# A change to a kernel

A Trainium2 kernel in raw Bass. Each change is traced through the code before it is run; then its result is given, and at the end why.

## The inputs

From the reference program:

~~~python
D_MODEL = 1024
BATCH = 1
SEQ = 1024
DEPTH = 1
DEC_BATCH = 8
DEC_SEQ = 8
PAST_LEN = 8192
PAGE_SIZE = 128
RW_HEAD = 64
RW_HEADS = D_MODEL // 128
RW_DIM = RW_HEADS * RW_HEAD
RW_DECAY_LORA = 64
RW_A_LORA = 64
RW_GATE_LORA = 128
RW_LN_EPS = 64e-5
RW_COLS = 3 * RW_DIM + RW_DECAY_LORA + RW_A_LORA + RW_GATE_LORA
SSM_DIM = D_MODEL
SSM_HEAD = 64
SSM_HEADS = SSM_DIM // SSM_HEAD
SSM_GROUPS = 2
SSM_STATE = 128
SSM_CONV = 4
SSM_CHUNK = 128
SSM_CONV_DIM = SSM_DIM + 2 * SSM_GROUPS * SSM_STATE
SSM_COLS = SSM_DIM + SSM_CONV_DIM + SSM_HEADS
GATE_COLS = 2 * D_MODEL
IN_COLS = RW_COLS + SSM_COLS + GATE_COLS
PEER_HEADS = 8
PEER_NKEYS = 128
PEER_EXPERTS = PEER_NKEYS * PEER_NKEYS
PEER_TOPK = 16
PEER_DKEY = 256
PEER_BLOCK = 128
NORM_EPS = 1e-6
kernel_name = 'rwkv7_mamba2_peer_hybrid_step'
~~~

The reference program's inputs, by name, type and shape:

~~~text
x_prompt: float32 [1, 1024, 1024]
x_sample: float32 [8, 8, 1024]
c_prompt: float32 [1, 1024]
c_sample: float32 [8, 1024]
state_shift: float32 [1, 8, 1024]
state_wkv: float32 [1, 8, 8, 64, 64]
state_conv: float32 [1, 8, 3, 1536]
state_ssm: float32 [1, 8, 16, 64, 128]
w_ada: float32 [1, 1024, 6144]
b_ada: float32 [1, 6144]
norm1_g: float32 [1, 1024]
w_in: float32 [1, 1024, 6416]
rw_mu: float32 [1, 1792]
rw_w0: float32 [1, 512]
rw_w2: float32 [1, 64, 512]
rw_a0: float32 [1, 512]
rw_a2: float32 [1, 64, 512]
rw_g2: float32 [1, 128, 512]
rw_k_k: float32 [1, 512]
rw_k_a: float32 [1, 512]
rw_r_k: float32 [1, 8, 64]
rw_ln_w: float32 [1, 512]
rw_ln_b: float32 [1, 512]
ssm_conv_w: float32 [1, 4, 1536]
ssm_conv_b: float32 [1, 1536]
ssm_dt_bias: float32 [1, 16]
ssm_A_log: float32 [1, 16]
ssm_D: float32 [1, 16]
ssm_norm_w: float32 [1, 1024]
w_pa: float32 [1, 512, 1024]
w_pb: float32 [1, 1024, 1024]
w_out: float32 [1, 1024, 1024]
norm2_g: float32 [1, 1024]
peer_wq: float32 [1, 1024, 2048]
peer_keys: float32 [1, 8, 2, 128, 128]
peer_u: float32 [1, 16384, 1024]
peer_v: float32 [1, 16384, 1024]
final_g: float32 [1024]
w_ada_f: float32 [1024, 2048]
b_ada_f: float32 [2048]
~~~

## The kernel

This version passes the check below. Parts that the changes do not touch are left out, as marked.

~~~python
from contextlib import ExitStack
import numpy as np
import concourse.bass as bass
from concourse import mybir
F32 = mybir.dt.float32
F32R = mybir.dt.float32r
I32 = mybir.dt.int32
U32 = mybir.dt.uint32
ALU = mybir.AluOpType
ACT = mybir.ActivationFunctionType
AX = mybir.AxisListType
P = 128
D = 1024
KC = D // P
SEQ = 1024
NSEQ, DSEQ = 8, 8
T = SEQ + NSEQ * DSEQ
TX = 1 + SEQ + NSEQ * (DSEQ + 1)
TXE = TX + TX % 2
NCOND = 1 + NSEQ
RH, RD = 8, 64
RDIM = RH * RD
NPAIR = RDIM // P
SH, SD, SG, SN = 16, 64, 2, 128
# ... lines 25 to 31 left out
CL = 64
NCH = SEQ // CL
SL = 128
# ... lines 35 to 40 left out
PCOLS = {}
_at = 0
for _name, _n in (("b_ada", 64), ("norm1_g", 8), ("norm2_g", 8), ("final_g", 8), ("mu_lora", 2),
                  ("conv_w", 48), ("conv_b", 12), ("ssm_norm_w", 8), ("ln_w", 4), ("ln_b", 4)):
    PCOLS[_name] = slice(_at, _at + _n)
    _at += _n
NPAR = _at
RWP_MU, RWP_W0, RWP_A0, RWP_KK, RWP_KA, RWP_RK = 0, 3, 4, 5, 6, 7
SH1, SC1, GT1, SH2, SC2, GT2, SHF, SCF = (8 * i for i in range(8))
ROW = 4 * P + D
ROW_V = 2 * P
ROW_RUNS = ((0, ROW_V + D), (P, ROW_V + D), (ROW_V, ROW_V + D + P), (ROW_V, ROW))
# ... lines 53 to 58 stand in the diff
    def __init__(self, sem, *steps, lead=1):
        self.sem, self.steps, self.n, self.lead = sem, list(steps), len(steps), lead
        assert len(set(steps)) == len(steps), steps
        self.next = 0
    def inc(self, step):
        assert self.steps[self.next % self.n] == step, (self.steps[self.next % self.n], step)
        self.next += 1
        return self.sem, 1
    def done(self, step, rounds=0):
        return rounds * self.n + self.steps.index(step) + 1
    def credit(self, eng):
        eng.sem_inc(self.sem, self.n * self.lead)
    def now(self, step, r):
        return r * self.n + (self.n * self.lead + self.steps.index(step) + 1)
    def before(self, step, r):
        return self.earlier(step, 1, r)
    def earlier(self, step, m, r):
# ... lines 76 to 81 stand in the diff
    return ap.rearrange("p a b -> p (a b)")
def banked(ps):
    return flat(ps[:, :, :])[:, BANKED_AT:BANKED_AT + T]
class Core:
    def __init__(self, nc, ctx, io):
        self.nc, self.ctx, self.io, self.sems, self.old = nc, ctx, io, [], []
    def sem(self, name):
        self.sems.append(self.nc.alloc_semaphore(name=name))
        return self.sems[-1]
# ... lines 91 to 94 left out
        self.nc.clear_and_free_semaphores(self.old)
        self.old = []
    def twin(self, name, shape, at=None):
        if at is None:
            at = self.nc.sbuf_base - 4 * int(np.prod(shape[1:]))
# ... lines 100 to 107 stand in the diff
    return k.nc.vector.scalar_tensor_tensor(out=k.mod[:, at:at + 8, :], in0=k.mod[:, at:at + 8, :], scalar=1.0,
                                            in1=bc(k.par[:, PCOLS[g]].unsqueeze(2), [P, 8, NCOND]),
                                            op0=ALU.add, op1=ALU.mult)
def phase_start(k, pj, low_at):
# ... lines 112 to 114 left out
    with ExitStack() as ctx:
        sb = lambda n, s, dt=F32: ctx.enter_context(nc.sbuf_tensor(n, s, dt))
        cT = k.cT
        ce = sb("ce", [P, KC, NCOND])
# ... lines 119 to 122 left out
        sq = nc.alloc_sbuf_tensor_at("norm1_sq", [P, 2, T], dtype=F32, offset=low_at)
        total = nc.alloc_sbuf_tensor_at("norm1_sq_sum", [P, T], dtype=F32, offset=low_at + 8 * T)
        rstd = sb("norm1_rstd", [P, T])
        ps = [ctx.enter_context(nc.psum_tensor(f"ada_ps{i}", [P, 512], F32)) for i in range(2)]
# ... lines 127 to 137 left out
        s_silu = k.sem("cond_silu_step")
# ... lines 139 to 144 left out
        s_sq = k.sem("norm1_square_done")
        s_add = k.sem("norm1_square_added")
        s_sum = k.sem("norm1_summed")
        s_r = k.sem("norm1_rstd_step")
# ... lines 149 to 155 left out
        with nc.Block() as block:
# ... lines 157 to 176 left out
            def _(act):
                act.wait_ge(s_c, 16)
                nc.scalar.activation(ce[:, :, :], cT[:, :, :], ACT.Exp, scale=-1.0).then_inc(s_exp, 1)
# ... lines 180 to 206 left out
            def _(pool):
# ... lines 208 to 214 left out
                nc.gpsimd.affine_select(out=k.ident[:, :], in_=k.ident[:, :], compare_op=ALU.not_equal, fill=1.0,
                                        base=0, pattern=[[-1, P]], channel_multiplier=1).then_inc(s_const, 1)
# ... lines 217 to 325 left out
CONV_IN = PADP + SEQ + NSEQ * (PADP + DSEQ)
# ... lines 327 to 335 left out
        self.whole, self.size, self.at = whole, size, 0
# ... lines 337 to 345 left out
class Projection:
    def __init__(self, k, ctx, xh, xl):
        nc = k.nc
        self.k, self.xh, self.xl = k, xh, xl
        sb = lambda n, s, dt=F32: ctx.enter_context(nc.sbuf_tensor(n, s, dt))
# ... lines 351 to 355 left out
        self.ps = ctx.enter_context(nc.psum_tensor("in_ps", [P, 5, 512], F32))
# ... lines 357 to 378 left out
        def at(part):
            a, b = EXT_CHUNKS[part]
            return self.ps[0:cols, 4, 256 * parity:256 * parity + b - a] if part == 2 else self.ps[0:cols, 2 * parity + part, 0:b - a]
# ... lines 382 to 443 left out
def phase_inputs(k, pj):
    nc, io = k.nc, k.io
    with ExitStack() as ctx:
        keep = ctx.enter_context(nc.sbuf_tensor("pre_keep", [P, T], F32))
        rp = ctx.enter_context(nc.sbuf_tensor("rwp_rp", [P, NPAIR * 8], F32))
        lw = ctx.enter_context(nc.sbuf_tensor("rwp_lw", [P, NPAIR, 2, P], F32))
        SIZE = 3 * TX + 13 * T
        arena = ctx.enter_context(nc.sbuf_tensor("pre_arena", [P, SIZE], F32))
        c_ = Slices(arena, SIZE)
        e, acc, sg = ([c_.take(P, CONV_IN) for i in range(2)] for n in range(3))
# ... lines 454 to 456 left out
        dx = c_.take(SH, TX)
        dkeep, dtx, ex, sq, poly = (c_.take(SH, T) for n in range(5))
        rec = dx[:, 0:T]
        rows = c_.take(SH, 3, T)
# ... lines 461 to 464 left out
        linv, lprev, cs, kk, rn, t1, kp, gate = (r_.take(P, T) for n in range(8))
        sw, a, lam = (x[:, i, 0:T] for i in range(3))
        bonus = cs
# ... lines 468 to 483 left out
        cw, cb = k.par[:, PCOLS["conv_w"]], k.par[:, PCOLS["conv_b"]]
# ... lines 485 to 490 left out
        PE = Progress(k.sem("rwp_pe"), "gate", "zw", "za", "norm", "bonus")
        AC = Progress(k.sem("rwp_act"), "gate", "sw", "a", "lam", "linv", "lprev", "ln", "rn")
        DV = Progress(k.sem("rwp_dve"), "sub", "mix", "kkr", "sq", "cs", "csx", "norm_floor", "am", "kp", "kk",
                      "b", "rk", "ends", "outs", "bonus")
# ... lines 495 to 505 left out
                        sp.wait_ge(CD.sem, CD.now("silu", m - 2))
# ... lines 507 to 568 left out
                def product(lhsT, rhs, step):
                    for a0, b0 in TOK_CHUNKS_BANKED:
                        mm = nc.tensor.matmul(pa[:, a0:b0], lhsT, rhs[:, a0:b0], start=True, stop=True)
                    mm.then_inc(*PE.inc(step))
# ... lines 573 to 577 left out
                            pe.wait_ge(DV.sem, DV.before("bonus", r))
                            product(lw[:, r, 1, :], lora[:, 1, :], "gate")
                        elif j == 1:
                            pe.wait_ge(AC.sem, AC.now("gate", r))
# ... lines 582 to 587 left out
                            pe.wait_ge(DV.sem, DV.now("sq", r))
# ... lines 589 to 619 left out
                        act.wait_ge(CD.sem, CD.before("silu", 2 * r))
# ... lines 621 to 629 left out
                        act.wait_ge(CD.sem, CD.now("silu", m))
# ... lines 631 to 655 left out
                    act.wait_ge(DV.sem, DV.before("bonus", r))
# ... lines 657 to 662 left out
                    act.wait_ge(PE.sem, PE.now("gate", r))
# ... lines 664 to 680 left out
                    act.wait_ge(AC.sem, AC.now("ln", r))
                    ac.activation(rn, rn, ACT.Exp, scale=-0.5).then_inc(*AC.inc("rn"))
                    evac(4)
                    act.wait_ge(AC.sem, AC.now("gate", r))
# ... lines 685 to 690 left out
                    act.wait_ge(DV.sem, DV.now("bonus", r))
# ... lines 692 to 742 left out
                        dve.wait_ge(CA.sem, CA.now("sigmoid", m))
                        s_ = sg[h][:, 0:CONV_OUT]
                        v.tensor_tensor(s_, a_, s_, ALU.mult).then_inc(*CD.inc("silu"))
# ... lines 746 to 764 left out
                    v.tensor_tensor(rn, kk, kk, ALU.mult).then_inc(*DV.inc("sq"))
# ... lines 766 to 769 left out
                    dve.wait_ge(PE.sem, PE.now("norm", r))
# ... lines 771 to 793 left out
                    dve.wait_ge(PE.sem, PE.now("bonus", r))
                    v.tensor_tensor(bonus, pa[:, 0:T], q[:, 2, :], ALU.mult).then_inc(*DV.inc("bonus"))
def halves():
    return slice(0, 64), slice(64, 128)
# ... lines 798 to 810 left out
    for rows in halves():
# ... lines 812 to 848 left out
    def __init__(self, k, ctx, tag, h, other=None):
        sb = lambda n, s: ctx.enter_context(k.nc.sbuf_tensor(f"{tag}_{n}{h}", s, F32))
# ... lines 851 to 858 left out
    nc, PE, AC, DV, h = k.nc, b.PE, b.AC, b.DV, ch.h
    ps = b.ps
    heads = [(p_, rows) for p_ in range(NPAIR) for rows in halves()]
# ... lines 862 to 867 left out
    for p_, rows in heads:
# ... lines 869 to 874 left out
    for p_, rows in heads:
        mm = nc.tensor.matmul(four(BANK_M)[rows, p_, :], in5[rows, KA, p_, :], in5[rows, BT, p_, :], start=True, stop=True)
# ... lines 877 to 880 left out
        for p_, rows in heads:
# ... lines 882 to 890 left out
        for p_, rows in heads:
# ... lines 892 to 895 left out
        for p_, rows in heads:
# ... lines 897 to 902 left out
    nc, PE, AC, h = k.nc, b.PE, b.AC, ch.h
# ... lines 904 to 913 left out
    v, PE, DV, h = k.nc.vector, b.PE, b.DV, ch.h
# ... lines 915 to 940 left out
        part = lambda ap: ap[:, :, needed]
# ... lines 942 to 950 left out
    def __init__(self, k, ctx, tag, levels, chunks, after_pe, after_act, after_dve, sets=1):
        sb = lambda n, s: ctx.enter_context(k.nc.sbuf_tensor(f"{tag}_{n}", s, F32))
# ... lines 953 to 956 left out
        self.ps = ctx.enter_context(k.nc.psum_tensor(f"{tag}_ps", [P, 8, 512], F32))
        each = lambda steps: [f"{s}_{h}" for h in chunks for s in steps]
        self.PE = Progress(k.sem(f"{tag}_pe"), *in_turn_steps(chunks, ["mt", "m", "tok"], [["mx"], ["xmx"]], levels), *each(after_pe))
        self.AC = Progress(k.sem(f"{tag}_act"), *in_turn_steps(chunks, ["tok"], [["mx"]], levels), *each(after_act))
        self.DV = Progress(k.sem(f"{tag}_dve"), *inverse_steps(chunks, levels), *each(after_dve))
class RwSampleBuffers:
    def __init__(self, k, ctx, b, chunk, levels):
        self.chunk, self.ps, self.rhs, self.u = chunk, b.ps, b.rhs, b.u
        after = lambda *steps: [f"{s}_0" for s in steps]
        self.PE = Progress(k.sem("rws_pe"), *in_turn_steps((0,), ["mt", "m", "tok"], [["mx"], ["xmx"]], levels),
                           *after("rhs", "u", "y", "s"))
        self.AC = Progress(k.sem("rws_act"), *in_turn_steps((0,), ["tok"], [["mx"]], levels), *after("u", "y"))
        self.DV = Progress(k.sem("rws_dve"), *inverse_steps((0,), levels),
                           *after("rhs", "umask", "s_add", "s"))
# ... lines 971 to 976 left out
        self.k, self.in5, self.S = k, right("in", [P, 5, NPAIR, CL]), right("state", [P, NSEQ, NPAIR, CL])
# ... lines 978 to 986 left out
        self.inx = [right(f"in{i}", [P, NXBC, SL]) for i in range(3)]
        self.rows = [right(f"rows{i}", [SH, 3, SL]) for i in range(2)]
        self.csb = [csb0, right("cs_all1", [P, SH, SL])]
# ... lines 990 to 996 left out
        rows = self.k.io["ssd_rows"]
# ... lines 998 to 1001 left out
        for q, part in enumerate(halves()):
            eng.dma_start(self.d[part, :], bc(self.k.io["ssm_D"][q:q + 1, :], [64, KC])).then_inc(self.k.s_d, 16)
def phase_rw_prompt(k, rws, ssd):
    nc, io = k.nc, k.io
    BANK_Y, BANK_S, BANK_MOD = 0, 1, 2
    with ExitStack() as ctx:
        b = RwBuffers(k, ctx, "rwc", LEVELS, (0, 1), [], [], [], sets=2)
        PE, AC, DV = b.PE, b.AC, b.DV
# ... lines 1010 to 1013 left out
        sb = lambda n, s: ctx.enter_context(nc.sbuf_tensor(f"rwc_{n}", s, F32))
        in5 = [k.first_chunk] + [sb(f"in{i}", [P, 5, NPAIR, CL]) for i in range(1, 4)]
        S = sb("state", [P, NPAIR, CL])
# ... lines 1017 to 1029 left out
        heads = [(p_, rows) for p_ in range(NPAIR) for rows in halves()]
# ... lines 1031 to 1048 left out
        with nc.Block() as block:
# ... lines 1050 to 1266 left out
            def _(dve):
# ... lines 1268 to 1294 left out
                def sample_inputs_masked():
                    dve.wait_ge(rws.s_in, 32)
                    n = 2 * NPAIR // KR_PIECES
                    src = rws.in5[:, 0:2, :, :].rearrange("p q a t -> p (q a) t").unsqueeze(2)
# ... lines 1299 to 1332 left out
def phase_ssd_prompt(k, ssd, smp, ob, d, z):
    nc, io = k.nc, k.io
    with ExitStack() as ctx:
        sb = lambda n, s: ctx.enter_context(nc.sbuf_tensor(f"sp_{n}", s, F32))
        two = lambda n, s: [sb(f"{n}{i}", s) for i in range(2)]
        inx, rows, csb, s_x, s_in = ssd.inx, ssd.rows, ssd.csb, ssd.s_x, ssd.s_in
        col = two("col", [P, 3, SH])
        cb = two("cb", [P, SG, SL])
        btok = two("btok", [P, SG, SN])
        xt = two("xt", [P, SH, SD])
        xd = two("xd", [P, SH, SD])
        w = two("w", [P, SH, SL])
        ce = two("ce", [P, SH, SL])
        end = two("end", [P, SH])
        S = sb("state", [P, SH, SD])
        ps = ctx.enter_context(nc.psum_tensor("sp_ps", [P, 8, 512], F32))
        cview = ps[:, 0, 0:3 * SH].rearrange("p (q h) -> p q h", q=3)
        bcv = ps[:, 1, :].rearrange("p (i g m) -> p i g m", i=2, g=SG)
        xv = ps[:, 2:4, :].rearrange("p a b -> p (a b)").rearrange("p (h m) -> p h m", h=SH)
        yv = ps[:, 4:6, :].rearrange("p a b -> p (a b)").rearrange("p (a l) -> p a l", a=KC)
# ... lines 1353 to 1360 left out
        with nc.Block() as block:
# ... lines 1362 to 1365 left out
                        sp.wait_ge(DB.sem, DB.done("skip", c - 3))
                    ssd.load_x(sp, c)
                    sp.wait_ge(PF.sem, PF.done("col", c - 2))
# ... lines 1369 to 1424 left out
                        act.wait_ge(DF.sem, DF.done("xd", c - 2))
                    a.activation(ce[h][:, :, :], csb[h][:, :, :], ACT.Exp).then_inc(*AF.inc("excs"))
                    act.wait_ge(PF.sem, PF.done("col", c))
                    a.activation(col[h][:, 0:2, :], cview[:, 0:2, :], ACT.Copy)
                    a.activation(col[h][:, 2, :], cview[:, 2, :], ACT.Exp).then_inc(*AF.inc("col"))
                    act.wait_ge(PF.sem, PF.done("bc", c))
                    a.activation(btok[h][:, :, :], bcv[:, 1, :, :], ACT.Copy).then_inc(*AF.inc("btok"))
                    act.wait_ge(AF.sem, AF.done("col", c))
# ... lines 1433 to 1438 left out
            def _(dve):
                v = nc.vector
                def front(c):
                    h = c % 2
                    dve.wait_ge(AF.sem, AF.done("btok", c))
                    v.tensor_tensor(cb[h][:, :, :], bcv[:, 0, :, :], bc(k.ssd_mask[:, :].unsqueeze(1), [P, SG, SL]),
                                    ALU.mult).then_inc(*DF.inc("cb"))
# ... lines 1446 to 1448 left out
                    v.tensor_tensor(xt[h][:, :, :], xv, bc(col[h][:, 0, :].unsqueeze(2), [P, SH, SD]), ALU.mult).then_inc(*DF.inc("x"))
                    dve.wait_ge(DF.sem, DF.done("x", c))
                    v.tensor_tensor(xd[h][:, :, :], xt[h][:, :, :], bc(col[h][:, 2, :].unsqueeze(2), [P, SH, SD]), ALU.mult).then_inc(*DF.inc("xd"))
                    v.tensor_copy(end[h][:, :], ce[h][:, :, SL - 1]).then_inc(*DF.inc("end"))
                    dve.wait_ge(DF.sem, DF.done("end", c))
                    for g in range(SG):
                        hh = slice(8 * g, 8 * g + 8)
                        last = v.tensor_tensor(ce[h][:, hh, :], ce[h][:, hh, :], bc(inx[c % 3][:, 10 + g:11 + g, :], [P, 8, SL]), ALU.mult)
                    last.then_inc(*DF.inc("ce"))
                    dve.wait_ge(AF.sem, AF.done("dec", c))
                    for g in range(SG):
                        hh = slice(8 * g, 8 * g + 8)
                        last = v.tensor_tensor(w[h][:, hh, :], w[h][:, hh, :], bc(cb[h][:, g:g + 1, :], [P, 8, SL]), ALU.mult)
                    last.then_inc(*DF.inc("w"))
                def back(c):
# ... lines 1464 to 1468 left out
                    last.then_inc(*DB.inc("skip"))
                    v.tensor_tensor(S[:, :, :], S[:, :, :], bc(end[h][:, :].unsqueeze(2), [P, SH, SD]), ALU.mult).then_inc(*DB.inc("decay"))
# ... lines 1471 to 1476 left out
                v.memset(S[:, :, :], 0.0).then_inc(s_S, 1)
# ... lines 1478 to 1490 left out
class SsdSampleInput:
    def __init__(self, k):
        L = NSEQ * DSEQ
        self.k = k
        self.inx, self.rows = k.lasting("ss_in", [P, NXBC, L]), k.lasting("ss_rows", [SH, 3, L])
        self.csb = k.lasting("ss_cs_all", [P, SH, L])
        self.s_in = k.sem("ss_in_loaded")
    def load(self, eng):
        io = self.k.io
        eng.dma_start(self.inx[:, :, :], io["xbc"][:, :, SEQ:T].rearrange("a p t -> p a t")).then_inc(self.s_in, 16)
        eng.dma_start(self.rows[:, :, :], io["ssd_rows"][:, :, SEQ:T]).then_inc(self.s_in, 16)
        one_row = io["ssd_rows"][:, 1:2, SEQ:T].rearrange("h o t -> o h t")
        eng.dma_start(self.csb[:, :, :], bc(one_row, [P, SH, NSEQ * DSEQ])).then_inc(self.s_in, 16)
# ... lines 1504 to 1512 left out
def rw_post_load(k, eng, p_, y, gate, bonus):
    h = p_ % 2
    eng.dma_start(y[h][:, :].rearrange("p (c t) -> p c t", t=CL),
                  k.io["rw_y"][:, :, p_, :].rearrange("c p t -> p c t")).then_inc(k.s_rw_in[h], 16)
    eng.dma_start(gate[h][:, :], k.io["rw_gate"][p_]).then_inc(k.s_rw_in[h], 16)
    eng.dma_start(bonus[h][:, :], k.io["rw_bonus"][p_]).then_inc(k.s_rw_in[h], 16)
def phase_ssd_samples_and_post(k, smp, oa, ob, d, z, mw):
# ... lines 1520 to 1525 stand in the diff
        y, gate, bonus = ([sb(f"{n}{i}", [P, T]) for i in range(2)] for n in ("y", "gate", "bonus"))
        S = sb("state", [P, NSEQ, SH, SD])
        col = sb("col", [P, 3, SH])
        cb = sb("cb", [P, SG, L])
        btok = sb("btok", [P, SG, SN])
# ... lines 1531 to 1549 stand in the diff
        s_sm = k.sem("ss_state_matmul")
        s_dec = k.sem("ss_state_decayed")
# ... lines 1552 to 1569 stand in the diff
            def _(sp):
                rw_post_load(k, sp, 0, y, gate, bonus)
                sp.dma_start(S[:, :, :, :].rearrange("p s h m -> p s (h m)"), io["ssmT"].rearrange("s n m -> n s m")).then_inc(s_S, 16)
# ... lines 1573 to 1579 stand in the diff
                    sp.dma_start(io["ssm_out"][1 + s0:3 + s0].rearrange("s n m -> n s m"),
                                 S[:, s0:s0 + 2, :, :].rearrange("p s h m -> p s (h m)")).then_inc(s_out, 16)
# ... lines 1582 to 1616 stand in the diff
                        for i, o_ in out:
                            nc.tensor.matmul(o_, xt[0:L, i, :], w[0:L, i, :], start=True, stop=False)
                        for s in range(NSEQ):
                            t = slice(DSEQ * s, DSEQ * s + DSEQ)
                            for i, o_ in out:
                                mm = nc.tensor.matmul(o_[:, t], S[:, s, i, :], ce[:, i, t], start=False, stop=s == NSEQ - 1)
                    return mm
# ... lines 1624 to 1633 left out
                for i in range(3):
                    mm = nc.tensor.matmul(cview[0:L, i, :], rows[:, i, :], k.ident[0:SH, 0:SH], start=True, stop=True)
                mm.then_inc(*PE.inc("col"))
                for g in range(SG):
                    nc.tensor.matmul(bcv[0:L, 0, g, 0:L], inx[:, 8 + g, :], inx[:, 10 + g, :], start=True, stop=True)
                    mm = nc.tensor.transpose(bcv[0:L, 1, g, :], inx[:, 8 + g, :], k.ident[:, :])
                mm.then_inc(*PE.inc("bc"))
# ... lines 1641 to 1713 stand in the diff
                a.activation(col[0:L, 0:2, :], cview[0:L, 0:2, :], ACT.Copy)
# ... lines 1715 to 1786 stand in the diff
                    for g in range(SG):
                        n = 2 * s + g
# ... lines 1789 to 1847 stand in the diff
    oa_r, ob_r, x1_r, xa_r = rounded
    as_f = lambda ap: ap.bitcast(F32)
    with ExitStack() as ctx:
        sb = lambda n, s, dt=F32: ctx.enter_context(nc.sbuf_tensor(f"mg_{n}", s, dt))
# ... lines 1852 to 1864 left out
        sq, total, tmp = [oa[:, i, :] for i in range(2)], oa[:, 2, :], oa[:, 3, :]
        ps = [ctx.enter_context(nc.psum_tensor(f"mg_ps{i}", [P, 3, 512], F32)) for i in range(2)]
# ... lines 1867 to 1878 left out
        s_sq = k.sem("mg_square_done")
        s_add = k.sem("mg_square_added")
        s_sum = k.sem("mg_squares_summed")
        s_r = k.sem("mg_rstd_step")
        s_a = k.sem("mg_scaled")
        PE = Progress(k.sem("mg_pe"), "a", "b")
        AC = Progress(k.sem("mg_act"), "ga", "gb")
        DV = Progress(k.sem("mg_dve"), "a", "b", "sum")
# ... lines 1887 to 1892 left out
        with nc.Block() as block:
            @block.sync
            def _(sp):
                def load_out(m):
                    sp.dma_start(wo[m % 4], io["w_out"][m]).then_inc(s_wo[m % 4], 16)
                def load_x(i):
                    part = slice(4 * i, 4 * i + 4)
                    sp.dma_start(x1[:, part, :], io["xT"][:, part, :]).then_inc(s_x[i], 16)
                for m in range(KC):
# ... lines 1902 to 1906 left out
                    if m >= 2:
                        sp.wait_ge(DV.sem, DV.done("sum", m - 2))
# ... lines 1909 to 1918 left out
                sp.wait_ge(DV.sem, DV.done("sum", KC - 1))
# ... lines 1920 to 1938 left out
            def _(pe):
                def product(out, wh, wl, xh, xl, n, ready):
                    for kc in range(n):
                        ready(kc)
                        for i, (w, x) in enumerate(((wh, xh), (wh, xl), (wl, xh))):
                            for a, b in TOK_CHUNKS_BANKED:
                                mm = nc.tensor.matmul(out[:, a:b], w[:, kc, :], x[:, kc, a:b], start=kc == 0 and i == 0,
                                                      stop=kc == n - 1 and i == 2)
                    return mm
# ... lines 1948 to 1966 left out
                        pe.wait_ge(DV.sem, DV.done("sum", KC - 1))
# ... lines 1968 to 2007 left out
                    act.wait_ge(DV.sem, DV.done("sum", kc))
# ... lines 2009 to 2023 left out
            def _(dve):
                v = nc.vector
                subtract = lambda out, in0, in1: v.tensor_tensor(out, in0, in1, ALU.subtract)
# ... lines 2027 to 2050 left out
                def scale(m):
                    a = k.mod[:, SC2 + m, :]
                    smp = token_views(x1[:, m, :])[1]
                    dve.wait_ge(s_xs[m], 16)
                    dve.wait_ge(s_sq, m + 1)
                    v.tensor_scalar(x1[:, m, 0:SEQ], x1[:, m, 0:SEQ], a[:, 0:1], None, ALU.mult).then_inc(s_a, 1)
                    v.tensor_tensor(smp, smp, bc(a[:, 1:NCOND].unsqueeze(2), [P, NSEQ, DSEQ]), ALU.mult).then_inc(s_a, 1)
# ... lines 2058 to 2078 left out
GTILES = 4
TG = GTILES * P
TD = T - TG
NTILE = -(-T // P)
LAST = T - (NTILE - 1) * P
NEG = -3.0e38
def phase_scores(k, early, x1, rstd, xg, xd, val, idx):
    nc, io = k.nc, k.io
    NQ = 2 * PH
    with ExitStack() as ctx:
# ... lines 2089 to 2113 left out
        with nc.Block() as block:
# ... lines 2115 to 2168 left out
            def _(act):
# ... lines 2170 to 2182 left out
                def high(kc):
# ... lines 2184 to 2188 left out
                    name, x, to, of = parts[2]
# ... lines 2190 to 2248 left out
                    def done(step):
                        dve.wait_ge(DV.sem, DV.done(step, i))
# ... lines 2251 to 2275 left out
TB = 64
NTB = TD // TB
BATCH = 8
SPREAD_GROUPS = 6
TOPK_GROUPS = 8
DTILES = NTILE - 1 - GTILES
SCORE_GROUPS = 3
# ... lines 2283 to 2288 left out
class EarlyGroups:
# ... lines 2290 to 2310 left out
    def more_buffers(self, ctx):
        right = lambda n: ctx.enter_context(self.k.nc.sbuf_tensor(f"eg_{n}", [P, KC, P], F32R, side="right"))
# ... lines 2313 to 2315 left out
    def banks(self, ctx, tag, count=RING):
        ps = [ctx.enter_context(self.k.nc.psum_tensor(f"{tag}_psa{i}", [P, 512], F32)) for i in range(count)]
# ... lines 2318 to 2548 left out
                    def done(S_, step):
                        dve.wait_ge(S_.sem, S_.now(step, j if S_ is EX else jj))
                        dve.reg_alu(two, two, 2, ALU.max)
# ... lines 2552 to 3234 left out
~~~

## The check

Each version is built for the chip and then run in the instruction-level simulator with its race detector on. The run must end, and the outputs must be finite and agree with the reference within bounds. A version can fail by a data race, a semaphore race, a deadlock, NaN or inf, wrong values, a read of memory that it has not written, or a refusal by the build. The simulator fills memory that was never written with NaN and refuses most reads of bytes that still belong to an earlier tile.

## Change 1, to the kernel above

~~~diff
--- before.py
+++ after.py
@@ -53,6 +53,8 @@
 ROW_ACT = (0, P, ROW_V + D, ROW_V + D + P)
 COPY_STRAIGHT, COPY_LOOP, COPY_CHUNK = 1, 2, 3
 EXT_CHUNKS = ((0, 512), (512, 842), (842, TXE))
+COL_TILE = 32
+COL_TILES = P // COL_TILE
 BANKED_AT = 224
 TOK_CHUNKS_BANKED = ((0, 512 - BANKED_AT), (512 - BANKED_AT, 1024 - BANKED_AT), (1024 - BANKED_AT, T))
 class Progress:
@@ -76,6 +78,8 @@
         return r * self.n + (self.steps.index(step) + 1 + self.n * (self.lead - m))
     def back(self, n, m, r):
         return self.now(self.steps[n - m], r) if n >= m else self.before(self.steps[n - m], r)
+def col_tile(q, rows=COL_TILE):
+    return slice(COL_TILE * q, COL_TILE * q + rows)
 def bc(ap, shape):
     return ap.broadcast_to(shape)
 def flat(ap):
@@ -100,8 +104,6 @@
         return self.nc.alloc_sbuf_tensor_at(name, shape, dtype=F32R, offset=at)
     def lasting(self, name, shape, dt=F32):
         return self.ctx.enter_context(self.nc.sbuf_tensor(name, shape, dt))
-COL_TILE = 32
-COL_TILES = P // COL_TILE
 ADA_FIRST = 16
 ADA_STEP = (64 - ADA_FIRST) // NCH
 def scale_gain(k, at, g):
@@ -1520,6 +1522,13 @@
     nc, io = k.nc, k.io
     L = NSEQ * DSEQ
     GT = KC // SG
+    QT = T // COL_TILES
+    CENTER_AT, SPREAD_AT = 448, 240
+    CENTER_CHUNKS = ((0, 512 - CENTER_AT), (512 - CENTER_AT, 1024 - CENTER_AT), (1024 - CENTER_AT, T))
+    SPREAD_CHUNKS = ((0, 0, QT), (1, QT, 2 * QT), (2, 2 * QT, 1024 - SPREAD_AT), (2, 1024 - SPREAD_AT, 3 * QT), (3, 3 * QT, T))
+    SLOT = {"rw0": 0, "rw1": 1, "so0": 2, "rw2": 0, "rw3": 1, "so1": 2}
+    EARLIER = {"rw2": "rw0", "rw3": "rw1", "so1": "so0"}
+    RSTD_OF = {"rw0": "rw01", "rw1": "rw01", "so0": "so0", "rw2": "last", "rw3": "last", "so1": "last"}
     with ExitStack() as ctx:
         sb = lambda n, s: ctx.enter_context(nc.sbuf_tensor(f"ss_{n}", s, F32))
         inx, rows, csb = smp.inx, smp.rows, smp.csb
@@ -1531,19 +1540,25 @@
         arena = sb("arena", [P, 3 * T])
         heads_of = lambda at, n: arena[:, at:at + SH * n].rearrange("p (h m) -> p h m", h=SH)
         xt, w, ce = heads_of(0, SD), heads_of(SH * SD, L), heads_of(SH * (SD + L), L)
-        sq, rs = [arena[:, i * T:(i + 1) * T] for i in range(2)], arena[:, 2 * T:3 * T]
+        sq = [arena[:, i * T:(i + 1) * T] for i in range(3)]
         xd = sb("xd", [P, SH, SD])
         end = sb("end", [P, NSEQ, SH])
         xm = [sb(f"xm{i}", [P, SH, SD]) for i in range(2)]
-        sg = sb("sigmoid", [P, T])
-        rw_rs = sb("rw_rs", [P, T])
+        ysq = sb("rw_square", [P, T])
+        rs = sb("rstd", [P, 3, QT])
+        center = sb("center", [P, P])
+        pick = sb("pick", [P, COL_TILES, P])
         ps = ctx.enter_context(nc.psum_tensor("ss_ps", [P, 2, 512], F32))
-        ps_so3 = ctx.enter_context(nc.psum_tensor("po_so_ps", [P, 3, 512], F32))
-        ps_so, ps_rw = banked(ps_so3), banked(ctx.enter_context(nc.psum_tensor("po_rw_ps", [P, 3, 512], F32)))
+        ps_sp3 = ctx.enter_context(nc.psum_tensor("po_spread_ps", [P, 3, 512], F32))
+        ps_ce3 = ctx.enter_context(nc.psum_tensor("po_center_ps", [P, 3, 512], F32))
+        spread_ps = flat(ps_sp3[:, :, :])[:, SPREAD_AT:SPREAD_AT + T]
+        center_ps = flat(ps_ce3[:, :, :])[:, CENTER_AT:CENTER_AT + T]
+        sum_ps = ps_ce3[:, 0, 0:QT]
         cview = ps[:, 0, 0:3 * SH].rearrange("p (q h) -> p q h", q=3)
         bcv = ps[:, 1, :].rearrange("p (i g m) -> p i g m", i=2, g=SG)
-        xv = ps_so3[:, 0:2, :].rearrange("p a b -> p (a b)").rearrange("p (h m) -> p h m", h=SH)
-        yv = ps_so3[:, 0, :].rearrange("p (a l) -> p a l", a=KC)
+        xv = ps_sp3[:, 0:2, :].rearrange("p a b -> p (a b)").rearrange("p (h m) -> p h m", h=SH)
+        yv = ps[:, 0, :].rearrange("p (a l) -> p a l", a=KC)
+        pair_sum = k.pairones[:, 64 - COL_TILE // 2:64 + COL_TILE // 2]
         s_S = k.sem("ss_state_loaded")
         s_out = k.sem("ss_state_stored")
         s_xm = k.sem("ss_masked_x")
@@ -1552,18 +1567,26 @@
         s_add = k.sem("ss_state_added")
         s_skip = k.sem("ss_y_gated")
         s_gp = k.sem("so_prompt_gated")
-        s_r = k.sem("so_rstd_step")
         s_n = k.sem("so_scaled")
+        s_pick = k.sem("po_pick_step")
+        s_ctr = k.sem("po_center_step")
+        s_silu = k.sem("so_silu_done")
+        s_sq = k.sem("so_square_done")
+        s_cp = k.sem("ro_centered_kept")
+        s_ysq = k.sem("ro_square_done")
+        s_cen = k.sem("ro_centered")
+        s_used = k.sem("so_square_summed")
+        s_norm = k.sem("ro_normed")
+        s_bonus = k.sem("ro_bonus_added")
+        s_gate = k.sem("ro_gated")
         PE = Progress(k.sem("ss_pe"), "col", "bc", "x", "y")
         AC = Progress(k.sem("ss_act"), "excs", "col", "btok", "dec")
-        DV = Progress(k.sem("ss_dve"), "cb", "x", "diff", "end", "ce", "xd", "w", "skip")
-        RP = Progress(k.sem("ro_pe"), "mean", "var")
-        RA = Progress(k.sem("ro_act"), "sq", "ln", "rstd")
-        RD_ = Progress(k.sem("ro_dve"), "center", "norm", "bonus", "gate")
-        SP = Progress(k.sem("so_pe"), "sum")
-        SA = Progress(k.sem("so_act"), "sigmoid")
-        SQ = Progress(k.sem("so_square"), "sq")
-        SU = Progress(k.sem("so_silu"), "silu")
+        DV = Progress(k.sem("ss_dve"), "cb", "x", "diff", "min", "end", "ce", "xd", "w", "dx", "skip")
+        SUM = Progress(k.sem("po_sum"), "rw0", "rw1", "so0", "rw2", "rw3", "so1")
+        KEPT = Progress(k.sem("po_sum_kept"), "rw0", "rw1", "so0", "rw2", "rw3", "so1")
+        LN = Progress(k.sem("po_ln"), "rw01", "so0", "rw23", "so1")
+        RS = Progress(k.sem("po_rstd"), "rw01", "so0", "last")
+        SPR = Progress(k.sem("po_spread"), "rw0", "rw1", "so0", "rw2", "rw3", "so1")
         at_of = lambda eng: (lambda S_, step: eng.wait_ge(S_.sem, S_.done(step)))
         with nc.Block() as block:
             @block.sync
@@ -1573,7 +1596,7 @@
                 rw_post_load(k, sp, 1, y, gate, bonus)
                 mw.load(sp, 0, mw.wa, mw.wb, mw.s_w)
                 for p_ in range(2, NPAIR):
-                    sp.wait_ge(RD_.sem, RD_.done("gate", p_ - 2))
+                    sp.wait_ge(s_gate, p_ - 1)
                     rw_post_load(k, sp, p_, y, gate, bonus)
                 for s0 in range(0, NSEQ, 2):
                     sp.wait_ge(s_add, 2 * (s0 + 2))
@@ -1582,35 +1605,59 @@
                 sp.wait_ge(s_out, 16 * (NSEQ // 2))
             @block.gpsimd
             def _(pool):
+                g = nc.gpsimd
+                g.memset(center[:, :], 0.0).then_inc(s_ctr, 1)
+                g.memset(pick[:, :, :], 0.0).then_inc(s_pick, 1)
+                pool.wait_ge(s_ctr, 1)
+                for i, part in enumerate(halves()):
+                    g.memset(center[part, part], -1.0 / RD).then_inc(s_ctr, 1)
+                    pool.wait_ge(s_ctr, i + 2)
+                g.tensor_tensor(center[:, :], center[:, :], k.ident[:, :], ALU.add).then_inc(s_ctr, 1)
+                pool.wait_ge(s_pick, 1)
+                for i in range(2):
+                    g.affine_select(out=pick[:, :, 64 * i:64 * i + 64], in_=pick[:, :, 64 * i:64 * i + 64], compare_op=ALU.not_equal,
+                                    fill=1.0, base=-(COL_TILE // 2) * i, pattern=[[-COL_TILE, COL_TILES], [0, 64]],
+                                    channel_multiplier=1).then_inc(s_pick, 1)
+                    pool.wait_ge(s_pick, i + 2)
                 k.clear_retired()
-                for i in range(KC):
-                    pool.wait_ge(SA.sem, SA.done("sigmoid", i))
-                    nc.gpsimd.tensor_tensor(z[:, i, :], z[:, i, :], sg[:, :], ALU.mult).then_inc(*SU.inc("silu"))
                 pool.wait_ge(PE.sem, PE.done("y"))
                 pool.wait_ge(DV.sem, DV.done("end"))
                 for s in range(NSEQ):
-                    nc.gpsimd.tensor_tensor(S[:, s, :, :], S[:, s, :, :], bc(end[:, s, :].unsqueeze(2), [P, SH, SD]),
-                                            ALU.mult).then_inc(s_dec, 1)
+                    g.tensor_tensor(S[:, s, :, :], S[:, s, :, :], bc(end[:, s, :].unsqueeze(2), [P, SH, SD]), ALU.mult).then_inc(s_dec, 1)
             @block.tensor
             def _(pe):
                 at = at_of(pe)
-                def product(out, ones, src, start, stop):
-                    for a, b in TOK_CHUNKS_BANKED:
-                        mm = nc.tensor.matmul(out[:, a:b], ones, src[:, a:b], start=start, stop=stop)
+                def centered(p_, kept=None):
+                    pe.wait_ge(k.s_rw_in[p_ % 2], 48 * (p_ // 2 + 1))
+                    if kept:
+                        at(KEPT, kept)
+                    else:
+                        pe.wait_ge(s_ctr, 4)
+                    for a, b in CENTER_CHUNKS:
+                        mm = nc.tensor.matmul(center_ps[:, a:b], center[:, :], y[p_ % 2][:, a:b], start=True, stop=True)
+                    mm.then_inc(s_cen, 1)
+                def quarter_sums(ones, src, start, stop):
+                    for q in range(COL_TILES):
+                        mm = nc.tensor.matmul(sum_ps[col_tile(q), :], ones, src[:, q * QT:q * QT + QT], start=start, stop=stop)
                     return mm
-                def mean(p_):
-                    pe.wait_ge(k.s_rw_in[p_ % 2], 48 * (p_ // 2 + 1))
-                    if p_:
-                        pe.wait_ge(RA.sem, RA.done("ln", p_ - 1))
-                    product(ps_rw, k.pairones[:, :], y[p_ % 2], True, True).then_inc(*RP.inc("mean"))
-                def var(p_):
-                    pe.wait_ge(RA.sem, RA.done("sq", p_))
-                    product(ps_rw, k.pairones[:, :], rw_rs, True, True).then_inc(*RP.inc("var"))
-                def total(i):
-                    pe.wait_ge(SQ.sem, SQ.done("sq", i))
-                    if i == GT:
-                        pe.wait_ge(s_r, 1)
-                    product(ps_so, k.ones[:, :], sq[i % 2], i % GT == 0, i % GT == GT - 1).then_inc(*SP.inc("sum"))
+                def head_sums(p_):
+                    pe.wait_ge(s_cp, p_ + 1)
+                    quarter_sums(pair_sum, ysq, True, True).then_inc(*SUM.inc(f"rw{p_}"))
+                def group_sums(g, kept):
+                    at(KEPT, kept)
+                    for i in range(GT * g, GT * g + GT):
+                        pe.wait_ge(s_sq, i + 1)
+                        mm = quarter_sums(k.ones[:, 0:COL_TILE], sq[i % 3], i % GT == 0, i % GT == GT - 1)
+                        if i % GT < GT - 1:
+                            mm.then_inc(s_used, 1)
+                    mm.then_inc(*SUM.inc(f"so{g}"))
+                def spread(of, read):
+                    at(RS, RSTD_OF[of])
+                    if read:
+                        pe.wait_ge(*read)
+                    for q, a, b in SPREAD_CHUNKS:
+                        mm = nc.tensor.matmul(spread_ps[:, a:b], pick[:, q, :], rs[:, SLOT[of], a - q * QT:b - q * QT], start=True, stop=True)
+                    mm.then_inc(*SPR.inc(of))
                 def heads(lo, hi):
                     for pair in range(lo // 2, hi // 2):
                         out = [(2 * pair + q, yv[rows, pair, :]) for q, rows in enumerate(halves())]
@@ -1641,73 +1688,75 @@
                 for i in range(KC):
                     mm = nc.tensor.transpose(xv[0:L, 2 * i:2 * i + 2, :].rearrange("p h m -> p (h m)"), inx[:, i, :], k.ident[:, :])
                 mm.then_inc(*PE.inc("x"))
-                mean(0)
+                centered(0)
                 pe.wait_ge(s_S, 16)
                 at(DV, "w")
-                heads(0, 4)
-                var(0)
-                heads(4, 8)
-                mean(1)
+                heads(0, 8)
+                head_sums(0)
                 heads(8, 12)
-                var(1)
+                centered(1, "rw0")
                 heads(12, 16).then_inc(*PE.inc("y"))
-                mean(2)
+                head_sums(1)
+                pe.wait_ge(s_pick, 3)
+                spread("rw0", None)
                 at(AC, "btok")
                 at(DV, "xd")
+                at(DV, "skip")
                 states(0)
-                total(0)
+                spread("rw1", (s_norm, 1))
                 states(1)
-                total(1)
-                var(2)
+                group_sums(0, "rw1")
                 states(2)
-                total(2)
+                centered(2, "so0")
                 states(3)
-                mean(3)
-                total(3)
+                spread("so0", (s_norm, 2))
+                head_sums(2)
                 states(4)
-                total(4)
+                centered(3, "rw2")
                 states(5)
-                var(3)
-                total(5)
+                head_sums(3)
                 states(6)
-                total(6)
                 states(7)
-                total(7)
+                group_sums(1, "rw3")
+                spread("rw2", (s_n, GT))
+                spread("rw3", (s_norm, 3))
+                spread("so1", (s_norm, 4))
             @block.scalar
             def _(act):
                 a = nc.scalar
                 at = at_of(act)
-                def sigmoid(i):
+                def silu(i):
                     act.wait_ge(k.s_z[i // 4], 128)
-                    if i:
-                        act.wait_ge(SU.sem, SU.done("silu", i - 1))
-                    a.activation(sg[:, :], z[:, i, :], ACT.Sigmoid).then_inc(*SA.inc("sigmoid"))
+                    a.activation(z[:, i, :], z[:, i, :], ACT.Silu).then_inc(s_silu, 1)
                 def centered_square(p_):
-                    act.wait_ge(RD_.sem, RD_.done("center", p_))
+                    act.wait_ge(s_cen, p_ + 1)
                     if p_:
-                        act.wait_ge(RD_.sem, RD_.done("norm", p_ - 1))
-                    a.activation(rw_rs[:, :], y[p_ % 2][:, :], ACT.Square).then_inc(*RA.inc("sq"))
-                def rw_rstd(p_):
-                    act.wait_ge(RP.sem, RP.done("var", p_))
-                    a.activation(rw_rs[:, :], ps_rw[:, 0:T], ACT.Ln, scale=1.0 / RD, bias=k.const[:, 1:2]).then_inc(*RA.inc("ln"))
-                    act.wait_ge(RA.sem, RA.done("ln", p_))
-                    a.activation(rw_rs[:, :], rw_rs[:, :], ACT.Exp, scale=-0.5).then_inc(*RA.inc("rstd"))
+                        at(SUM, f"rw{p_ - 1}")
+                    a.activation(ysq[:, :], center_ps, ACT.Square).then_inc(s_ysq, 1)
+                    a.activation(y[p_ % 2][:, :], center_ps, ACT.Copy).then_inc(s_cp, 1)
+                def keep_sums(of):
+                    at(SUM, of)
+                    if of in EARLIER:
+                        at(SPR, EARLIER[of])
+                    a.activation(rs[:, SLOT[of], :], sum_ps, ACT.Copy).then_inc(*KEPT.inc(of))
+                def ln(step, slots, last, count, eps):
+                    at(KEPT, last)
+                    a.activation(rs[:, slots, :], rs[:, slots, :], ACT.Ln, scale=1.0 / count, bias=k.const[:, eps:eps + 1]).then_inc(*LN.inc(step))
+                def rstd(step, slots, last):
+                    at(LN, last)
+                    a.activation(rs[:, slots, :], rs[:, slots, :], ACT.Exp, scale=-0.5).then_inc(*RS.inc(step))
                 def masked_x(s):
                     if s >= 2:
                         act.wait_ge(s_sm, 2 * (s - 1))
                     a.activation(xm[s % 2][0:L, :, :], xd[0:L, :, :], ACT.Copy, scale=k.seq_rows[0:L, s:s + 1]).then_inc(s_xm, 1)
                 def square(i):
                     act.wait_ge(s_gp, i + 1)
-                    if i >= 2:
-                        act.wait_ge(SP.sem, SP.done("sum", i - 2))
-                    a.activation(sq[i % 2], ob[:, i, :], ACT.Square).then_inc(*SQ.inc("sq"))
-                def so_rstd(g):
-                    act.wait_ge(SP.sem, SP.done("sum", GT * g + GT - 1))
-                    if g:
-                        act.wait_ge(s_n, GT)
-                    a.activation(rs, ps_so[:, 0:T], ACT.Ln, scale=1.0 / (GT * P), bias=k.const[:, 0:1]).then_inc(s_r, 1)
-                    act.wait_ge(s_r, 2 * g + 1)
-                    a.activation(rs, rs, ACT.Exp, scale=-0.5).then_inc(s_r, 1)
+                    reused = i - 3
+                    if reused == GT - 1:
+                        at(SUM, "so0")
+                    elif reused >= 0:
+                        act.wait_ge(s_used, reused + 1 - reused // GT)
+                    a.activation(sq[i % 3], ob[:, i, :], ACT.Square).then_inc(s_sq, 1)
                 act.wait_ge(smp.s_in, 48)
                 a.activation(ce, csb[:, :, :], ACT.Exp).then_inc(*AC.inc("excs"))
                 at(PE, "col")
@@ -1715,72 +1764,75 @@
                 a.activation(col[0:L, 2, :], cview[0:L, 2, :], ACT.Exp).then_inc(*AC.inc("col"))
                 at(PE, "bc")
                 a.activation(btok[0:L, :, :], bcv[0:L, 1, :, :], ACT.Copy).then_inc(*AC.inc("btok"))
-                sigmoid(0)
-                sigmoid(1)
-                at(DV, "diff")
+                silu(0)
+                silu(1)
+                at(DV, "min")
                 a.activation(w[0:L, :, :], w[0:L, :, :], ACT.Exp).then_inc(*AC.inc("dec"))
+                silu(2)
                 centered_square(0)
-                sigmoid(2)
-                sigmoid(3)
-                rw_rstd(0)
-                centered_square(1)
-                sigmoid(4)
-                sigmoid(5)
-                rw_rstd(1)
+                silu(3)
+                silu(4)
+                keep_sums("rw0")
+                silu(5)
                 at(DV, "xd")
                 masked_x(0)
+                centered_square(1)
+                silu(6)
+                silu(7)
                 masked_x(1)
-                sigmoid(6)
-                sigmoid(7)
-                centered_square(2)
+                keep_sums("rw1")
+                ln("rw01", slice(0, 2), "rw1", RD, 1)
+                rstd("rw01", slice(0, 2), "rw01")
                 act.wait_ge(s_skip, 1)
                 square(0)
                 square(1)
+                square(2)
                 masked_x(2)
-                rw_rstd(2)
+                square(3)
                 masked_x(3)
-                square(2)
-                square(3)
+                keep_sums("so0")
+                ln("so0", slice(2, 3), "so0", GT * P, 0)
+                rstd("so0", slice(2, 3), "so0")
+                centered_square(2)
+                square(4)
                 masked_x(4)
+                keep_sums("rw2")
+                square(5)
+                masked_x(5)
                 centered_square(3)
-                masked_x(5)
-                so_rstd(0)
-                square(4)
-                square(5)
-                rw_rstd(3)
+                square(6)
                 masked_x(6)
+                keep_sums("rw3")
+                ln("rw23", slice(0, 2), "rw3", RD, 1)
                 masked_x(7)
-                square(6)
                 square(7)
-                so_rstd(1)
+                keep_sums("so1")
+                ln("so1", slice(2, 3), "so1", GT * P, 0)
+                rstd("last", slice(0, 3), "so1")
             @block.vector
             def _(dve):
                 v = nc.vector
                 at = at_of(dve)
                 lnw, lnb = k.par[:, PCOLS["ln_w"]], k.par[:, PCOLS["ln_b"]]
                 nw = k.par[:, PCOLS["ssm_norm_w"]]
-                def center(p_):
-                    dve.wait_ge(RP.sem, RP.done("mean", p_))
-                    yt = y[p_ % 2][:, :]
-                    v.scalar_tensor_tensor(out=yt, in0=ps_rw[:, 0:T], scalar=-1.0 / RD, in1=yt, op0=ALU.mult,
-                                           op1=ALU.add).then_inc(*RD_.inc("center"))
                 def gated(p_):
                     yt, h = y[p_ % 2][:, :], p_ % 2
-                    dve.wait_ge(RA.sem, RA.done("rstd", p_))
-                    v.scalar_tensor_tensor(out=yt, in0=yt, scalar=lnw[:, p_:p_ + 1], in1=rw_rs[:, :], op0=ALU.mult,
-                                           op1=ALU.mult).then_inc(*RD_.inc("norm"))
-                    dve.wait_ge(RD_.sem, RD_.done("norm", p_))
+                    at(SPR, f"rw{p_}")
+                    dve.wait_ge(s_cp, p_ + 1)
+                    v.scalar_tensor_tensor(out=yt, in0=yt, scalar=lnw[:, p_:p_ + 1], in1=spread_ps, op0=ALU.mult,
+                                           op1=ALU.mult).then_inc(s_norm, 1)
+                    dve.wait_ge(s_norm, p_ + 1)
                     v.scalar_tensor_tensor(out=yt, in0=yt, scalar=lnb[:, p_:p_ + 1], in1=bonus[h][:, :], op0=ALU.add,
-                                           op1=ALU.add).then_inc(*RD_.inc("bonus"))
-                    dve.wait_ge(RD_.sem, RD_.done("bonus", p_))
-                    v.tensor_tensor(oa[:, p_, :], yt, gate[h][:, :], ALU.mult).then_inc(*RD_.inc("gate"))
+                                           op1=ALU.add).then_inc(s_bonus, 1)
+                    dve.wait_ge(s_bonus, p_ + 1)
+                    v.tensor_tensor(oa[:, p_, :], yt, gate[h][:, :], ALU.mult).then_inc(s_gate, 1)
                 def gate_prompt(i):
-                    dve.wait_ge(SU.sem, SU.done("silu", i))
+                    dve.wait_ge(s_silu, i + 1)
                     v.tensor_tensor(ob[:, i, 0:SEQ], ob[:, i, 0:SEQ], z[:, i, 0:SEQ], ALU.mult).then_inc(s_gp, 1)
                 def scale(g):
-                    dve.wait_ge(s_r, 2 * g + 2)
+                    at(SPR, f"so{g}")
                     for j in range(GT * g, GT * g + GT):
-                        v.scalar_tensor_tensor(out=ob[:, j, :], in0=ob[:, j, :], scalar=nw[:, j:j + 1], in1=rs,
+                        v.scalar_tensor_tensor(out=ob[:, j, :], in0=ob[:, j, :], scalar=nw[:, j:j + 1], in1=spread_ps,
                                                op0=ALU.mult, op1=ALU.mult).then_inc(s_n, 1)
                 def add_state(s):
                     dve.wait_ge(s_dec, s + 1)
@@ -1789,59 +1841,43 @@
                         sv = S[:, s, 8 * g:8 * g + 8, :]
                         dve.wait_ge(s_sm, n + 1)
                         v.tensor_tensor(sv, sv, ps[:, n % 2, :].rearrange("p (h m) -> p h m", h=8), ALU.add).then_inc(s_add, 1)
+                by_group = lambda ap: ap.rearrange("p (g h) l -> p g h l", g=SG)
                 at(AC, "btok")
                 v.tensor_tensor(cb[0:L, :, :], bcv[0:L, 0, :, 0:L], bc(k.ssd_mask_smp[0:L, 0:L].unsqueeze(1), [L, SG, L]),
                                 ALU.mult).then_inc(*DV.inc("cb"))
                 at(PE, "x")
                 v.tensor_tensor(xt[0:L, :, :], xv[0:L, :, :], bc(col[0:L, 0, :].unsqueeze(2), [L, SH, SD]), ALU.mult).then_inc(*DV.inc("x"))
-                for i in range(SH):
-                    last = v.tensor_scalar(w[0:L, i, :], csb[0:L, i, :], col[0:L, 1, i:i + 1], 0.0, ALU.subtract, ALU.min)
-                last.then_inc(*DV.inc("diff"))
+                v.tensor_tensor(w[0:L, :, :], csb[0:L, :, :], bc(col[0:L, 1, :].unsqueeze(2), [L, SH, L]), ALU.subtract).then_inc(*DV.inc("diff"))
+                at(DV, "diff")
+                v.tensor_scalar(w[0:L, :, :], w[0:L, :, :], 0.0, None, ALU.min).then_inc(*DV.inc("min"))
                 at(AC, "excs")
                 v.tensor_copy(end[:, :, :], ce[:, :, DSEQ - 1:L:DSEQ].rearrange("p h s -> p s h")).then_inc(*DV.inc("end"))
                 at(DV, "end")
-                for g in range(SG):
-                    hh = slice(8 * g, 8 * g + 8)
-                    last = v.tensor_tensor(ce[:, hh, :], ce[:, hh, :], bc(inx[:, 10 + g:11 + g, :], [P, 8, L]), ALU.mult)
-                last.then_inc(*DV.inc("ce"))
+                v.tensor_tensor(by_group(ce), by_group(ce), bc(inx[:, 10:12, :].unsqueeze(2), [P, SG, 8, L]), ALU.mult).then_inc(*DV.inc("ce"))
                 v.tensor_tensor(xd[0:L, :, :], xt[0:L, :, :], bc(col[0:L, 2, :].unsqueeze(2), [L, SH, SD]), ALU.mult).then_inc(*DV.inc("xd"))
                 at(AC, "dec")
-                for g in range(SG):
-                    hh = slice(8 * g, 8 * g + 8)
-                    last = v.tensor_tensor(w[0:L, hh, :], w[0:L, hh, :], bc(cb[0:L, g:g + 1, :], [L, 8, L]), ALU.mult)
-                last.then_inc(*DV.inc("w"))
-                center(0)
-                gate_prompt(0)
-                gate_prompt(1)
-                gated(0)
-                center(1)
-                gate_prompt(2)
-                gate_prompt(3)
-                gated(1)
-                gate_prompt(4)
-                gate_prompt(5)
-                gate_prompt(6)
-                gate_prompt(7)
+                v.tensor_tensor(by_group(w[0:L]), by_group(w[0:L]), bc(cb[0:L, :, :].unsqueeze(2), [L, SG, 8, L]), ALU.mult).then_inc(*DV.inc("w"))
+                v.tensor_tensor(ob[:, :, SEQ:T], inx[:, 0:KC, :], bc(d[:, :].unsqueeze(2), [P, KC, L]), ALU.mult).then_inc(*DV.inc("dx"))
+                for i in range(KC):
+                    gate_prompt(i)
                 at(PE, "y")
-                for i in range(KC):
-                    last = v.scalar_tensor_tensor(out=ob[:, i, SEQ:T], in0=inx[:, i, :], scalar=d[:, i:i + 1], in1=yv[:, i, :],
-                                                  op0=ALU.mult, op1=ALU.add)
-                last.then_inc(*DV.inc("skip"))
+                at(DV, "dx")
+                v.tensor_tensor(ob[:, :, SEQ:T], ob[:, :, SEQ:T], yv, ALU.add).then_inc(*DV.inc("skip"))
                 at(DV, "skip")
                 v.tensor_tensor(ob[:, :, SEQ:T], ob[:, :, SEQ:T], z[:, :, SEQ:T], ALU.mult).then_inc(s_skip, 1)
-                center(2)
+                gated(0)
                 add_state(0)
+                gated(1)
                 add_state(1)
-                gated(2)
                 add_state(2)
                 add_state(3)
-                center(3)
+                scale(0)
                 add_state(4)
                 add_state(5)
-                scale(0)
+                add_state(6)
+                gated(2)
+                add_state(7)
                 gated(3)
-                add_state(6)
-                add_state(7)
                 scale(1)
 def phase_merge(k, oa, ob, x1, xa, rounded, rstd, mw):
     nc, io = k.nc, k.io
~~~

### Trace

**Step 1. Inventory.**
- Top hunks: `COL_TILE`, `COL_TILES` move up; `col_tile(q)` slices 32 partitions.
- Constants: `QT`=272, `CENTER_AT`, `SPREAD_AT`, their chunk lists, slot tables.
- Buffers: `sg`, `rw_rs` go; `ysq`, `rs` [P,3,272], `center`, `pick` come; `sq` gets three arena thirds. PSUM stays 2+3+3 banks; `yv` moves to `ps` bank 0; `sum_ps` lies in bank 0 of `ps_ce3`.
- Semaphores: eight go, sixteen come; `DV` gains "min", "dx".
- sync waits `s_gate`. gpsimd builds `center`, `pick` and loses the z multiplies.
- PE: `centered`, `head_sums`, `group_sums`, `spread`. ACT: `silu`, `keep_sums`, `ln`, `rstd`, three-slot squares. DVE: merged ops, no `center`, new order.

**Step 2. Chunk geometry.** T=1088=4·272. `center_ps` covers flat columns 448..1535; chunks 0..64, 64..576, 576..1088 end at flat 512, 1024, 1536, so each stays in one bank and has at most 512 columns. `spread_ps` covers 240..1327; bank edges fall at 272 and 784. Chunk (2,544,784) reads `rs` 0..240 and (2,784,816) reads 240..272. Coverage is complete.

**Step 3. Do the constants compute the same statistic?** `center` is 0, then -1/64 on both diagonal blocks, then plus identity: symmetric, so the matmul gives y minus the head mean. `pairones[:, 48:80]`, by its name and former use block-diagonal, puts head 0's sum in rows 32q..32q+15 and head 1's in 32q+16..32q+31. `affine_select` fills 1 where p - 32q - 16i = 0, for columns 64i..64i+63. So `pick` takes row 32q for head 0 and 32q+16 for head 1. For `so`, all 32 rows hold the same sum. All four tiles write all 128 partitions of `sum_ps`, so `rs` has no unwritten row to feed 0·NaN.

**Step 4. Pool ordering.** The Trainium skill's GPSIMD page warns that consecutive Pool instructions do not order the cores. Here `s_ctr` goes 1, 2, 3, with waits at 1, 2, 3 before the next, and the add makes 4; `centered(0)` waits 4. `s_pick` goes 1, 2, 3; PE waits 3 before `spread("rw0", None)`.

**Step 5. Bank 0 of `ps_ce3` is shared. Can a centred write meet a read of sums, or an open group?** PE order there is c0, h0, c1, h1, g0, c2, h2, c3, h3, g1. Each h waits `s_cp` p+1, after both ACT reads of `center_ps`, Copy following Square on FIFO ACT. c1 waits KEPT rw0, g0 waits KEPT rw1, c2 KEPT so0, c3 KEPT rw2, g1 KEPT rw3. No sum read overlaps a PE write. `start` clears bits per bank and quadrant (the Trainium skill's PSUM page). Each group issues four sources per quadrant with nothing else in that bank between them, and the q tiles are different quadrants. The accumulation survives.

**Step 6. `s_ysq` is never waited on; is `ysq` covered?** The reader `quarter_sums(pair_sum, ysq...)` waits `s_cp`, incremented by the later Copy on the same engine. ACT is strict FIFO, so that completion follows the Square. Rewriting `ysq` waits `SUM` of the previous pair.

**Step 7. `spread_ps`.** `xv` shares it; DVE's "x" precedes "w", on which PE waits before any spread. Then rw1 waits `s_norm` 1, so0 waits 2, rw2 waits `s_n` 4, rw3 waits `s_norm` 3, so1 waits 4: each the last DVE read of the preceding content. Each DVE use takes one PSUM input.

**Step 8. `yv` in `ps` bank 0.** Earlier tenant `cview` is read by ACT up to "col"; heads follow `at(DV, "w")`, which follows "dec". Next tenant `states(0)` follows the added `at(DV, "skip")`, after the read of `yv`.

**Step 9. `rs` slots.** `keep_sums("rw2")` waits SPR rw0, rw3 waits SPR rw1, so1 waits SPR so0. `ln` waits KEPT; `rstd` waits LN 1, 2, 4. The last Exp covers slots 0..2: slots 0, 1 logged by rw23, slot 2 by so1, no slot exponentiated twice. Issue orders of SUM, KEPT, LN, RS, SPR match their declarations, so `inc` asserts hold.

**Step 10. Square slots.** square(3) waits `s_used` 1, (4) 2, (5) 3; square(6) reuses i=3 and waits SUM so0; square(7) reuses i=4 and waits 4+1-1=4. Group 0 gives 3 increments, i=4 gives the fourth. `sq[2]` covers 2176..3263, over `ce`; the squares follow `s_skip`, after PE "y", the last reader of `ce`.

**Step 11. Deadlock?**
- Start: spread rw0 needs RS rw01, hence `head_sums(1)`, already issued by PE. ACT's wait for "xd" is met before DVE waits on "dec". DVE's `gate_prompt(7)` needs silu(7), before `keep_sums("rw1")`.
- Middle: `states(1)` needs `add_state(0)`, which precedes `gated(1)`. `group_sums(0)` needs square(3), behind masked_x(2) with `s_sm`≥2, met by `states(0)`. c2 needs `s_gate` 1 and KEPT so0; masked_x(3) before it needs `s_sm` 4, met by `states(1)`. The inside of `states` is left out; `add_state` fixes its pace.
- End: masked_x(7) needs `s_sm` 12, from `states(5)`. square(7) needs group 1's first matmul, after `states(7)`, which needs masked_x(7), already issued. `states(7)` needs adds through `add_state(6)`, before `gated(2)`. The rw2, rw3 and so1 spreads alternate with `gated(2)`, `gated(3)`, `scale(1)`. No cycle appears.

**Step 12. DVE rewrites.** DV issue order is cb, x, diff, min, end, ce, xd, w, dx, skip, as declared. "min" waits "diff"; "ce" waits "end", which also covers `xt` for "xd"; "skip" waits "dx" and PE "y". The subtract then min equals the former pair. `by_group` operands have three free dims [2,8,64], within the 3-D patterns listed for tensor_tensor. `d` had no wait in the removed block either; its first wait, if any, is in lines left out.

**Step 13. y buffers.** ACT's Copy into `y` follows `s_cen`, after PE read it; DVE waits `s_cp`. Reload p waits `s_gate` p-1, so pair 2 waits 1 and pair 3 waits 2. Pair loads add 48: thresholds 48, 48, 96, 96 agree.

**Step 14. Silu in place.** z waits `s_z` at 128; `gate_prompt(i)` waits `s_silu` i+1, and the sample multiply follows all eight. The Trainium skill lists Silu as an activation; whether the simulator implements it is not shown.

**Step 15. Space.** Words per partition: -2176 + 1088 + 816 + 128 + 512 = +368, about 1.4 KiB; the total cannot be formed. Eight more semaphores likewise.

**Step 16. Weighing.** No fault is found. The riskiest new access is the sharing of `ps_ce3` bank 0 between centred values and sums, closed by `at(KEPT, kept)` and `pe.wait_ge(s_cp, p_ + 1)`. Residual doubt is Silu support, space and the unseen `states`. The forecast is a pass.

Verdict before the run: it passes the check (chance of passing: 77 in 100).

### Result

The version passed the check.

## Why change 1 passed

A near version failed with a data race:

~~~text
PsumBankConflict: PSUM bank conflict (core 0): PE WRITE(po_center_ps) and the earlier Activation READ(po_center_ps) both use PSUM bank 5, partitions 0-31, and nothing orders them: the earlier instruction is Activation instruction #612 and engine PE is only synchronized with Activation instructions through #611.
Prior Instruction I-11230 : ACT Activation out=[dt.float32@ss_y0_set:[[1088, 128], [1, 1088]]] in=[dt.float32@po_center_ps_set+448:[[1536, 128], [1, 1088]], 0, 1, 0] func=ActivationFunctionType.Copy  update:S[ro_centered_kept]++1
[cut]
~~~

From that version to this one (the hunks that bear on the fault; 10 others are left out):

~~~diff
--- before.py
+++ after.py
@@ -1640,11 +1641,9 @@
                         mm = nc.tensor.matmul(sum_ps[col_tile(q), :], ones, src[:, q * QT:q * QT + QT], start=start, stop=stop)
                     return mm
-                def head_sums(p_, last_ln):
-                    if last_ln:
-                        at(LN, last_ln)
-                    pe.wait_ge(s_ysq, p_ + 1)
+                def head_sums(p_):
+                    pe.wait_ge(s_cp, p_ + 1)
                     quarter_sums(pair_sum, ysq, True, True).then_inc(*SUM.inc(f"rw{p_}"))
-                def group_sums(g, last_ln):
-                    at(LN, last_ln)
+                def group_sums(g, kept):
+                    at(KEPT, kept)
                     for i in range(GT * g, GT * g + GT):
                         pe.wait_ge(s_sq, i + 1)
~~~

The change packs the quarter sums into a bank that the centred values also fill: `sum_ps = ps_ce3[:, 0, 0:QT]`, while `center_ps` starts at column 448 of the same bank. The columns differ, but the rule counts banks. The PSUM page says two engines on one bank and quadrant collide, reads included, at any address; the message applies the same rule.

ACT reads `center_ps` twice per pair: Square, then Copy. `head_sums` must therefore follow the Copy. Here it does: `pe.wait_ge(s_cp, p_ + 1)`, and `s_cp` is incremented by that Copy. ACT is strict FIFO, so this wait also covers the Square that fills `ysq`.

In place of `s_cp`, the near version's `head_sums` waited on `pe.wait_ge(s_ysq, p_ + 1)`, the Square's semaphore. Its message fits: the reader is I-11230, a Copy updating `ro_centered_kept`, Activation #612, and PE is synchronized through #611, likely the Square. The PE writer is cut off; partitions 0-31 fit `col_tile(0)`, and the output `ss_y0` makes `head_sums(0)` the likely one, or `head_sums(2)`.

In the other direction, `at(KEPT, kept)` holds back the next centred write until ACT has copied the sums out. What removing that wait alone would do was not run.

On a chip. No chip run of this version is shown, and a pass in the simulator leaves that open.

The trace in hindsight. Step 5 decided it: "Each h waits `s_cp` p+1, after both ACT reads of `center_ps`" names the order the near version lacked. Step 6 adds why leaving `s_ysq` unwaited is safe. Recounted: the spread edges 272 and 784, the square waits 1, 2, 3 and 4, `s_sm` 12 for masked_x(7), +368 words, and eight semaphores removed against sixteen added all agree. Step 3 took `pairones` by its name, step 11 the inside of `states`, step 12 any wait on `d`, and step 15 the space total from lines left out. The pass settles those, and step 14's Silu doubt, for the simulator only.

To carry over. When two results share a PSUM bank and quadrant in different columns, check that each TensorE write into them is ordered behind the last earlier ACT or VectorE read of the other result, which need not be the read that produced its own operand.
